# A change to a kernel

A Trainium2 kernel in Tile for eight cores. Each change is traced through the code before it is run; then its result is given, and at the end why.

## The inputs

From the reference program:

~~~python
D_MODEL = 1024
BATCH = 1
SEQ = 1024
DEPTH = 1
N_META = 16
ATTN_WIDTH = D_MODEL // 2
SSM_WIDTH = D_MODEL - ATTN_WIDTH
N_ATTN_HEADS = 4
QK_DIM = ATTN_WIDTH // N_ATTN_HEADS // 2
V_DIM = 2 * QK_DIM
ROT_DIM = QK_DIM // 4
ROPE_THETA = 500000.0
SSM_GROUP = 16
N_SSM_GROUPS = SSM_WIDTH // SSM_GROUP
SSM_STATE = 64
D_FF = -(-8 * D_MODEL // (3 * 256)) * 256
Q_BLOCK = 128
EPS = 1e-6
QK_COLS = N_ATTN_HEADS * QK_DIM
V_COLS = N_ATTN_HEADS * V_DIM
IN_COLS = 4 * QK_COLS + V_COLS + SSM_WIDTH
kernel_name = "hybrid_diffattn_s5_parallel_heads"
_first_inputs = setup_float32
_narrow_inputs = setup_float32
~~~

The reference program's inputs, by name, type and shape, before any split over the cores:

~~~text
x: bfloat16 [1, 1024, 1024]
meta: bfloat16 [16, 1024]
pre_mix_g: bfloat16 [1, 1024]
w_in: bfloat16 [1, 1024, 2048]
lambda_q1: bfloat16 [1, 64]
lambda_k1: bfloat16 [1, 64]
lambda_q2: bfloat16 [1, 64]
lambda_k2: bfloat16 [1, 64]
subln_g: bfloat16 [1, 128]
a_re: bfloat16 [1, 32, 64]
a_im: bfloat16 [1, 32, 64]
log_dt: bfloat16 [1, 32]
b_re: bfloat16 [1, 32, 64, 16]
b_im: bfloat16 [1, 32, 64, 16]
c_re: bfloat16 [1, 32, 16, 64]
c_im: bfloat16 [1, 32, 16, 64]
d_skip: bfloat16 [1, 512]
w_glu: bfloat16 [1, 512, 512]
b_glu: bfloat16 [1, 512]
ssm_out_g: bfloat16 [1, 512]
w_out: bfloat16 [1, 1024, 1024]
post_mix_g: bfloat16 [1, 1024]
pre_ffn_g: bfloat16 [1, 1024]
w_gate: bfloat16 [1, 1024, 2816]
w_up: bfloat16 [1, 1024, 2816]
w_down: bfloat16 [1, 2816, 1024]
post_ffn_g: bfloat16 [1, 1024]
~~~

## The kernel

This version passes the check below. Parts that the changes do not touch are left out, as marked.

~~~python
import math
import ml_dtypes
import numpy as np
import concourse.bass as bass
from concourse import mybir
from concourse.replica_groups import get_cc_xor_peer_info
BF = mybir.dt.bfloat16
F32 = mybir.dt.float32
ACT = mybir.ActivationFunctionType
ALU = mybir.AluOpType
AX = mybir.AxisListType
ALL8 = (("core_a", "core_b", "hbm"))
D = 1024
NM = 16
LP = 1040
EPS = 1e-6
DFF = 1408
NF = 11
NCH = 130
MAGIC = 12582912.0
NEG = -1.0e30
def input_shard_spec():
# ... lines 23 to 35 left out
def _const_a():
    c = np.zeros((128, 404), np.float32)
    c[:, 0:128] = np.eye(128)
    for n in range(64):
        c[64 + n, 128 + n] = 1.0
        c[n, 128 + 64 + n] = -1.0
    c[:, 256:385] = np.arange(1, 130)[None, :]
    c[:, 385:393] = np.arange(7, -1, -1)[None, :]
    c[:, 393:401] = np.arange(1, 9)[None, :]
    c[0:64, 401] = 1.0
    c[64:128, 401] = -1.0
    return c.astype(ml_dtypes.bfloat16)
def _const_b():
    c = np.zeros((128, 384), np.float32)
    q = np.arange(128)
    c[:, 0:128] = np.where(q[None, :] <= q[:, None], 0.0, NEG)
    c[:, 128:256] = np.where(q[:, None] <= q[None, :], 0.0, NEG)
    for i in range(8):
        for h in range(16):
            c[h, 256 + i * 16 + h] = 1.0
    return c.astype(ml_dtypes.bfloat16)
def _rope():
    pos = np.arange(LP, dtype=np.float32)
    inv = (500000.0 ** (-np.arange(0, 16, 2, dtype=np.float32) / 16)).astype(np.float32)
    ang = pos[None, :] * inv[:, None]
    cs = np.cos(ang)
    sn = np.sin(ang)
    both = np.stack([np.concatenate([cs, cs], 0), np.concatenate([-sn, sn], 0)], axis=1)
    return np.ascontiguousarray(both).astype(ml_dtypes.bfloat16)
def _selectors():
    c = np.zeros((128, 1376), np.float32)
    u = c[:, 0:480].reshape(128, 2, 240)
    y = c[:, 480:1376].reshape(128, 8, 112)
    for p in range(128):
        if p % 64 >= 32:
            u[p, (p // 16) % 2, 112 + p % 16] = 1.0
        y[p, p // 16, 48 + p % 16] = 1.0
    return c.astype(ml_dtypes.bfloat16)
def kernel(tc, ins, outs):
    nc = tc.nc
    out = outs[0]
    consts = [nc.inline_tensor(c, name=n) for n, c in (("ca_d", _const_a()), ("cb_d", _const_b()), ("rope_d", _rope()), ("sel_d", _selectors()))]
    with (
        tc.sbuf_pool(name="sb", bufs=1) as pool,
        tc.psum_pool(name="pp", bufs=1) as pp,
    ):
        _Kernel(nc, tc, ins, out, pool, pp, consts).run()
class _Kernel:
    def __init__(self, nc, tc, ins, out, pool, pp, consts):
        self.nc, self.tc, self.ins, self.out = nc, tc, ins, out
        self.pool, self.pp = pool, pp
        self.ca_d, self.cb_d, self.rope_d, self.sel_d = consts
        self.bulk = []
        self.gate = None
        self.qparts = {}
    def sb(self, shape, dt=BF, name=None, bufs=None, tag=None, keep=False):
        pool = self.pool if keep else self.cur
        kw = {}
        if bufs is not None:
            kw["bufs"] = bufs
        if tag is not None:
            kw["tag"] = tag
        return pool.tile(shape, dt, name=name, **kw)
    def bank(self):
        return self.pp.tile([128, 512], F32, name="mm", bufs=6)
    def warm(self, n, moving, bank=None):
        b = self.bank() if bank is None else bank
        for _ in range(n):
            self.nc.tensor.matmul(b[:], self.ident, moving, start=True, stop=True)
    def tbank(self):
        return self.pp.tile([128, 1024], BF, name="tp", bufs=2)
    def bulk_dma(self, out, in_):
        ins = self.nc.sync.dma_start(out=out, in_=in_)
        if self.gate is not None:
            self.tc.add_manual_dep(
                ins.ins, self.gate.ins.name,
                mybir.DependencyInfo(mybir.DependencyClass.Sync, mybir.DependencyReason.DATA),
                reason="after the attention exchange",
            )
            self.gate = None
        elif len(self.bulk) >= 2:
            self.tc.add_manual_dep(
                ins.ins, self.bulk[-2].ins.name,
                mybir.DependencyInfo(mybir.DependencyClass.Sync, mybir.DependencyReason.DATA),
                reason="few bulk loads in flight",
            )
        self.bulk.append(ins)
    def run(self):
        nc, tc, pool = self.nc, self.tc, self.pool
        sb = self.sb
        self.cur = pool
        self.ysend = sb([64, 8, 128], name="ysend")
        self.yrecv = sb([64, 8, 128], name="yrecv")
        self.osend = sb([128, 8, 128], name="osend")
        self.orecv = sb([128, 8, 128], name="orecv")
        self.h2 = sb([128, 2, 8, 128], name="h2")
        self.precv = sb([128, 1024], name="precv")
        self.fin = sb([128, 1024], name="fin")
        with tc.manual_schedule():
            group = [list(range(8))]
            with tc.sbuf_pool(name="early", bufs=1) as self.cur:
                with tc.collective(
                    replica_groups=group, shared_outs=[self.yrecv[:], self.orecv[:]], sems=2,
                ) as self.cc:
# ... lines 140 to 142 left out
                    self.glu()
            with tc.sbuf_pool(name="late", bufs=1, reuse_waits="tile") as self.cur:
                self.loads2()
                with tc.collective(
# ... lines 147 to 152 left out
    def loads(self):
        nc, ins, sb = self.nc, self.ins, self.sb
        V, P, A = nc.vector, nc.gpsimd, nc.scalar
        xs = [sb([128, 2, 1024], name="xi", bufs=4) for _ in range(4)]
        self.xs = xs
        wraw = sb([128, 8, 320], name="wraw")
# ... lines 159 to 166 left out
        A.dma_start(out=ca[:], in_=self.ca_d[:])
        self.ca = ca
        self.ident = ca[:, 0:128]
        self.swap = ca[:, 128:256]
        self.cidx = ca[:, 256:385]
# ... lines 172 to 180 left out
        A.dma_start(out=xm[:], in_=ins["meta"][:, :])
        gpre = sb([128, 8], name="gpre")
        A.dma_start(out=gpre[:], in_=ins["pre_mix_g"][0].rearrange("(k p) -> p k", p=128))
# ... lines 184 to 195 left out
        A.dma_start(out=b1[0:64], in_=ins["b_re"][0].rearrange("g p h -> p g h"))
        A.dma_start(out=b1[64:128], in_=ins["b_im"][0].rearrange("g p h -> p g h"))
# ... lines 198 to 288 left out
    def ssm_params_mm(self):
        nc, sb = self.nc, self.sb
        V = nc.vector
        dl = sb([4, 4], name="dl")
        V.tensor_scalar(dl[:], self.ident[0:4, 0:4], self.ldt[:], None, ALU.mult)
        ps = self.bank()
        id4 = self.ident[0:4, 0:4]
        for j in range(2):
            for d in range(2):
                nc.tensor.matmul(ps[d * 64:(d + 1) * 64, j * 4:j * 4 + 4], self.arow[:, j, :], id4, start=True, stop=True)
        nc.tensor.matmul(ps[:, 8:12], self.ones[0:4, :], dl[:], start=True, stop=True)
        self.pa_ps = ps
    def ssm_params_pa(self):
        sb = self.sb
        V = self.nc.vector
        pa = sb([128, 12], F32, name="pa")
        V.tensor_copy(pa[:], self.pa_ps[:, 0:12])
        self.pa = pa
        sgn = sb([128, 1], F32, name="sgn")
        V.tensor_copy(sgn[:], self.ca[:, 401:402])
        self.sgn = sgn
    def ssm_params_c_mm(self):
        nc, sb = self.nc, self.sb
        A = nc.scalar
        pb = self.bank()
        nc.tensor.matmul(pb[:, 0:64], self.swap, self.b1[:].rearrange("p a b -> p (a b)"), start=True, stop=True)
        cnr, cni = self.cn[:, 0], self.cn[:, 1]
        id64 = self.ident[0:64, 0:64]
        for o, (lo, hi) in ((64, (cnr, cnr)), (128, (cni, cni)), (192, (cnr, cni))):
            nc.tensor.matmul(pb[0:64, o:o + 64], lo, id64, start=True, stop=True)
            nc.tensor.matmul(pb[64:128, o:o + 64], hi, id64, start=True, stop=True)
        self.pb = pb
    def ssm_params_c_ev(self):
        sb = self.sb
        A = self.nc.scalar
# ... lines 324 to 334 left out
        self.cm, self.cc2, self.cs2 = cm, cc2, cs2
    def ssm_params_d(self):
        pd = self.bank()
        self.nc.tensor.matmul(pd[:, 0:4], self.rep16, self.dsk[:], start=True, stop=True)
        dcol = self.sb([128, 4], F32, name="dcol")
        self.nc.scalar.copy(dcol[:], pd[:, 0:4])
        self.dcol = dcol
    def ssm_params_a(self):
        nc, sb = self.nc, self.sb
        P = nc.gpsimd
        pa = self.pa
        are, aim = pa[:, 0:4], pa[:, 4:8]
# ... lines 347 to 358 left out
        kk = sb([128, 2, 4, 16], F32, name="kk")
        P.tensor_scalar(kk[:], turn[:], MAGIC, MAGIC, ALU.add, ALU.subtract)
        P.tensor_tensor(turn[:], turn[:], kk[:], ALU.subtract)
        den = sb([128, 4], F32, name="den")
        t4 = sb([128, 4], F32, name="t4")
# ... lines 364 to 367 left out
        self.marg, self.turn, self.are, self.aim = marg, turn, are, aim
    def ssm_params_dt(self):
        dt = self.sb([128, 4], F32, name="dt")
        self.nc.scalar.activation(dt[:], self.pa[:, 8:12], ACT.Exp)
        self.dt = dt
    def ssm_params_mag(self):
        nc, sb = self.nc, self.sb
        A = nc.scalar
        mag = sb([128, 4, 16], F32, name="mag")
        A.activation(mag[:], self.marg[:], ACT.Exp)
        self.mag = mag
    def ssm_params_act(self):
        nc, sb = self.nc, self.sb
        A = nc.scalar
        sc = sb([128, 2, 4, 16], F32, name="sc")
        A.activation(sc[:], self.turn[:], ACT.Sin, scale=6.2831845)
        self.sc = sc
    def ssm_params_a2(self):
        nc, sb = self.nc, self.sb
        P = nc.gpsimd
        V = nc.vector
        mag, turn, sc, are, aim = self.mag, self.turn, self.sc, self.are, self.aim
# ... lines 390 to 404 left out
        P.tensor_tensor(t6[:], nr[:], aim, ALU.mult)
        P.tensor_tensor(fi[:], fi[:], t6[:], ALU.subtract)
        self.fr, self.fi = fr, fi
        self.pre, self.pim = pre, pim
    def ssm_params_a2b(self, rden):
        P = self.nc.gpsimd
        P.tensor_tensor(self.fr[:], self.fr[:], rden[:], ALU.mult)
        P.tensor_tensor(self.fi[:], self.fi[:], rden[:], ALU.mult)
    def ssm_params_a3(self):
        sb = self.sb
        P = self.nc.gpsimd
# ... lines 416 to 420 left out
        bb2 = sb([128, 4, 16], F32, name="bb2")
        tb = sb([128, 4, 16], F32, name="tb")
        tb2 = sb([128, 4, 16], F32, name="tb2")
        P.tensor_tensor(bb[:], frb, b1[:], ALU.mult)
        P.tensor_tensor(tb[:], fib, b2[:], ALU.mult)
        P.tensor_tensor(bb[:], bb[:], tb[:], ALU.subtract)
        P.tensor_tensor(bb2[:], frb, b2[:], ALU.mult)
        P.tensor_tensor(tb2[:], fib, b1[:], ALU.mult)
        P.tensor_tensor(bb2[:], bb2[:], tb2[:], ALU.add)
        self.bbs = (bb, bb2)
    def ssm_params_z(self, gs):
        nc, sb = self.nc, self.sb
        P = nc.gpsimd
        mag, pre, pim = self.mag, self.pre, self.pim
        bb, bb2 = self.bbs
        Z = self.Z
        if 0 in gs:
            self.z1 = sb([128, 4, 8, 16], F32, name="z1", tag="s512", bufs=2)
            self.z2 = sb([128, 4, 8, 16], F32, name="z2", tag="s512", bufs=2)
        z1, z2 = self.z1, self.z2
        s3 = [128, 8, 16]
        for g in gs:
            P.tensor_tensor(z1[:, g], pre[:, g, 0:8].unsqueeze(2).broadcast_to(s3), bb[:, g].unsqueeze(1).broadcast_to(s3), ALU.mult)
            P.tensor_tensor(z2[:, g], pim[:, g, 0:8].unsqueeze(2).broadcast_to(s3), bb2[:, g].unsqueeze(1).broadcast_to(s3), ALU.mult)
    def ssm_params_z2a(self):
        self.nc.gpsimd.tensor_tensor(self.Z[:, :, 0:8, :], self.z1[:], self.z2[:], ALU.subtract)
    def ssm_params_z2(self):
        nc, sb = self.nc, self.sb
        P = nc.gpsimd
        mag, pre, pim = self.mag, self.pre, self.pim
        dg = sb([128, 4, 128], name="dg")
        P.tensor_tensor(
            dg[:], self.ident.unsqueeze(1).broadcast_to([128, 4, 128]),
            self.dcol[:].unsqueeze(2).broadcast_to([128, 4, 128]), ALU.mult,
        )
        self.dg = dg
        PA = sb([128, 4, 8], F32, name="PA")
        PB = sb([128, 4, 8], F32, name="PB")
        P.tensor_copy(PA[0:64], pre[0:64, :, 8:16])
        P.tensor_copy(PA[64:128], pim[64:128, :, 8:16])
        P.tensor_copy(PB[0:64], pim[0:64, :, 8:16])
        P.tensor_copy(PB[64:128], pre[64:128, :, 8:16])
        self.PA, self.PB = PA, PB
    def ssm_rot(self):
        nc, sb = self.nc, self.sb
        V, A = nc.vector, nc.scalar
        C2PI = 6.2831845
        rot = sb([128, 4, 129], F32, name="rot")
        kr = sb([128, 4, 129], F32, name="kr")
        cb = self.cidx.unsqueeze(1).broadcast_to([128, 4, 129])
        V.tensor_tensor(rot[:], self.turn[:, 0, :, 15:16].broadcast_to([128, 4, 129]), cb, ALU.mult)
        V.tensor_scalar(kr[:], rot[:], MAGIC, MAGIC, ALU.add, ALU.subtract)
        self.rot, self.kr = rot, kr
    def ssm_rot2(self):
        nc, sb = self.nc, self.sb
        V, A = nc.vector, nc.scalar
        C2PI = 6.2831845
        rot, kr = self.rot, self.kr
        V.tensor_tensor(rot[:], rot[:], kr[:], ALU.subtract)
        V.scalar_tensor_tensor(kr[:], rot[:], -1.0, rot[:], ALU.mult, ALU.max)
        rsin = sb([128, 4, 129], F32, name="rsin")
        rcos = sb([128, 4, 129], F32, name="rcos")
        A.activation(rsin[:], rot[:], ACT.Sin, scale=C2PI)
        A.activation(rcos[:], kr[:], ACT.Sin, scale=-C2PI, bias=self.halfpi[:])
        self.rsin, self.rcos = rsin, rcos
        A.copy(self.rho[:, :, 1:129], self.mag[:, :, 15:16].broadcast_to([128, 4, 128]))
    def ssm_params_e(self):
        nc, sb = self.nc, self.sb
        A = nc.scalar
        Zf = self.Z[:].rearrange("p g i h -> p g (i h)")
        E = sb([128, 4, 2, 128], name="E")
        for gp in range(2):
            pe = self.bank()
            for gg in range(2):
                g = gp * 2 + gg
                for s in range(2):
                    rhs = self.ident if s == 0 else self.swap
                    nc.tensor.matmul(pe[:, (gg * 2 + s) * 128:(gg * 2 + s + 1) * 128], Zf[:, g, 0:128], rhs, start=True, stop=True)
            A.copy(E[:, gp * 2:gp * 2 + 2].rearrange("p a b c -> p (a b c)"), pe[:])
        self.E = E
    def ssm_params_t(self):
        nc, sb = self.nc, self.sb
        A = nc.scalar
        Zf = self.Z[:].rearrange("p g i h -> p g (i h)")
        tp = self.bank()
        for g in range(4):
            nc.tensor.matmul(tp[:, g * 128:(g + 1) * 128], self.ident, self.dg[:, g], start=True, stop=False, skip_group_check=True)
            for j in range(8):
                nc.tensor.matmul(
                    tp[:, g * 128 + j * 16:g * 128 + j * 16 + 16],
                    Zf[:, g, (7 - j) * 16:(7 - j) * 16 + 128],
                    self.cm[:, g * 16:(g + 1) * 16], start=False, stop=True, skip_group_check=True,
                )
        T = sb([128, 4, 128], name="T")
        A.copy(T[:].rearrange("p a b -> p (a b)"), tp[:])
        self.T = T
    def ssm_params_c(self):
        nc, sb = self.nc, self.sb
        P = nc.gpsimd
        cim, cre, PA, PB = self.cc2, self.cs2, self.PA, self.PB
        s3 = [128, 8, 16]
        G = sb([128, 4, 8, 16], name="G")
        ga = sb([128, 4, 8, 16], F32, name="ga", tag="s512", bufs=2)
        gb = sb([128, 4, 8, 16], F32, name="gb", tag="s512", bufs=2)
        for g in range(4):
            gs = slice(g * 16, (g + 1) * 16)
            P.tensor_tensor(ga[:, g], PA[:, g].unsqueeze(2).broadcast_to(s3), cre[:, gs].unsqueeze(1).broadcast_to(s3), ALU.mult)
            P.tensor_tensor(gb[:, g], PB[:, g].unsqueeze(2).broadcast_to(s3), cim[:, gs].unsqueeze(1).broadcast_to(s3), ALU.mult)
        P.tensor_tensor(G[:], ga[:], gb[:], ALU.subtract)
        self.G = G
    def ssm_params_g2(self):
        nc, sb = self.nc, self.sb
        pg = self.bank()
        nc.tensor.matmul(pg[:], self.swap, self.G[:].rearrange("p g a b -> p (g a b)"), start=True, stop=True)
        G2 = sb([128, 4, 8, 16], name="G2")
        nc.scalar.copy(G2[:].rearrange("p g a b -> p (g a b)"), pg[:])
        self.G2 = G2
    def lam_a(self):
        nc, sb = self.nc, self.sb
        V = nc.vector
        lt = sb([1, 2, 64], F32, name="lt")
        lv = self.lam[:].rearrange("p (a b) c -> p a b c", b=2)
        nc.gpsimd.tensor_tensor(lt[:], lv[:, :, 0, :], lv[:, :, 1, :], ALU.mult)
        ls = sb([1, 2], F32, name="ls")
        lj = sb([1, 64], F32, name="lj")
        for j in range(2):
            nc.scalar.activation(lj[:], lt[:, j], ACT.Copy, accum_out=ls[:, j:j + 1])
        self.ls = ls
    def lam_b(self):
        nc, sb = self.nc, self.sb
        le = sb([1, 2], F32, name="le")
        nc.scalar.activation(le[:], self.ls[:], ACT.Exp)
        nl = sb([1, 1], F32, name="nl")
        nc.vector.scalar_tensor_tensor(nl[:], le[:, 1:2], -0.2, le[:, 0:1], ALU.add, ALU.subtract)
        self.nl = nl
    def lam_c(self):
        nc, sb = self.nc, self.sb
        pl = self.bank()
        nc.tensor.matmul(pl[:, 0:1], self.onesf[:], self.nl[:], start=True, stop=True)
        nlam = sb([128, 1], F32, name="nlam", keep=True)
        nc.vector.tensor_copy(nlam[:], pl[:, 0:1])
        self.nlam = nlam
    def early(self):
        nc, sb = self.nc, self.sb
        V, A, P = nc.vector, nc.scalar, nc.gpsimd
# ... lines 566 to 575 left out
        U = sb([128, 4, NCH], name="U")
        self.qT, self.kT, self.vt, self.U, self.ut = qT, kT, vt, U, ut
        junk = sb([128, 1024], name="junk", keep=True)
        self.junk = junk
        ssh = [sb([128, 5], F32, name="ssh", bufs=2) for _ in range(2)]
        V.memset(ssh[0][:, 4:5], 1.0)
        rh = [sb([128, 5], F32, name="rh", bufs=2) for _ in range(2)]
        rhl = [sb([128, 2, 5], name="rhl", bufs=2) for _ in range(2)]
        ssm_ = ssh[0][0:NM, 4:5]
        rm = rh[0][0:NM, 4:5]
        rml = rhl[0][0:NM, :, 4]
        Z = sb([128, 4, 15, 16], name="Z")
        V.memset(Z[:], 0.0)
        self.Z = Z
        rho = sb([128, 4, 129], F32, name="rho")
        V.memset(rho[:, :, 0:1], 0.0)
        self.rho = rho
        def xtile(i):
            return self.xs[i // 2][:, i % 2, :]
        def scaled(dst, src, n):
            V.tensor_tensor(wl[:, :, dst:dst + n], raw[:, :, src:src + n], gb.broadcast_to([128, 8, n]), ALU.mult)
        def square(i):
            A.activation(junk[:], xtile(i), ACT.Square, scale=1.0 / 32, accum_out=ssh[i // 4][:, i % 4:i % 4 + 1])
        def flip(xi, n, col, ev=True):
            tp = self.tbank()
            for k in range(8):
                nc.tensor.transpose(tp[:, k * 128:k * 128 + n], xi[:, k * 128:(k + 1) * 128], self.ident[0:n, 0:n])
            flips[col] = tp, n
            if ev:
                evac_col(col)
        flips = {}
        def evac_col(col):
            tp, n = flips[col]
            V.tensor_copy(xT[:, :, col:col + n], tp[:].rearrange("p (k c) -> p k c", c=128)[:, :, 0:n])
        def evac(i):
            evac_col(NM + i * 128)
        def flip_tile(i, ev=True):
            flip(xtile(i), 128, NM + i * 128, ev)
        def rstd_of(ss, r, w):
            P.tensor_scalar(r, ss, EPS, None, ALU.add)
            P.tensor_tensor(r, r, self.mhalf[0:r.shape[0], 0:w], ALU.pow)
        def rstd_x(h):
            n = 4 if h else 5
            rstd_of(ssh[h][:, 0:n], rh[h][:, 0:n], n)
        def split(h):
            n = 4 if h else 5
            V.tensor_copy(rhl[h][:, 0, 0:n], rh[h][:, 0:n])
            V.tensor_tensor(rhl[h][:, 1, 0:n], rh[h][:, 0:n], rhl[h][:, 0, 0:n], ALU.subtract)
        def proj_mm(ps, s, col, n):
            for k in range(8):
                nc.tensor.matmul(ps, wl[:, k, s:s + 128], xT[:, k, col:col + n], start=(k == 0), stop=(k == 7))
        def turned(p1, p2, col, n):
            t1 = sb([128, 512], name="t1", bufs=2)
            t2 = sb([128, 512], name="t2", bufs=2)
            V.tensor_tensor(t1[:, 0:n], p1, self.cos[:, col:col + n], ALU.mult)
            V.tensor_tensor(t2[:, 0:n], p2, self.sin[:, col:col + n], ALU.mult)
            V.tensor_tensor(t1[:, 0:n], t1[:, 0:n], t2[:, 0:n], ALU.add)
            return t1
        def rope(t, p2, R, col, n):
            rs = sb([128, 512], F32, name="rs", bufs=2)
            A.copy(rs[:, 0:n], R)
            V.tensor_tensor(ut[:, col:col + n], p2, rs[:, 0:n], ALU.mult)
            V.tensor_tensor(kT[0:64, col:col + n], t[64:128, 0:n], R[64:128, 0:n], ALU.mult)
            if col >= NM:
                V.tensor_tensor(qT[0:64, col - NM:col - NM + n], t[0:64, 0:n], R[0:64, 0:n], ALU.mult)
        def rows(ps, h, i, w):
            src = rhl[h][:, :, i] if w == 128 else rml
            for j in range(2):
                n = src.shape[0]
                nc.tensor.matmul(ps, src[:, j:j + 1].broadcast_to([n, 128]), self.ident[0:n, 0:n], start=(j == 0), stop=(j == 1))
        def proj_meta():
            b = self.bank()
            rows(b[:, 0:NM], None, None, NM)
            proj_mm(b[:, NM:2 * NM], 0, 0, NM)
            proj_mm(b[:, 2 * NM:3 * NM], 128, 0, NM)
            p2_ = b[:, 2 * NM:3 * NM]
            rope(turned(b[:, NM:2 * NM], p2_, 0, NM), p2_, b[:, 0:NM], 0, NM)
        def r_rows(h):
            R = self.bank()
            for i in range(4):
                rows(R[:, i * 128:(i + 1) * 128], h, i, 128)
            return R
        def p_half(h, s, warm=0):
            p = self.bank()
            self.warm(warm, self.xs[0][:, 0, 0:512], p)
            proj_mm(p[:], s, NM + h * 512, 512)
            return p
        def vproj_mm(h):
            ps = self.bank()
            self.vps = ps
            for a in range(4):
                for k in range(8):
                    c = NM + h * 512 + a * 128
                    nc.tensor.matmul(ps[:, a * 128:(a + 1) * 128], xT[:, k, c:c + 128], wl[:, k, 256:384], start=(k == 0), stop=(k == 7))
        def vproj_ev(h):
            ps = self.vps
            for a in range(4):
                A.activation(vt[:, 1 + h * 4 + a, 0:128], ps[:, a * 128:(a + 1) * 128], ACT.Copy, scale=rh[h][:, a:a + 1])
        def vproj_meta():
            ps = self.bank()
            for k in range(8):
                nc.tensor.matmul(ps[0:NM, 0:128], xT[:, k, 0:NM], wl[:, k, 256:384], start=(k == 0), stop=(k == 7))
            A.activation(vt[0:NM, 0, 0:128], ps[0:NM, 0:128], ACT.Copy, scale=rm)
        def chunked():
            uv = ut[:].rearrange("p (c j) -> p j c", j=8)
            for gp in range(2):
                pu = self.bank()
                b = 64 * gp
                for gg in range(2):
                    for j in range(8):
                        nc.tensor.matmul(
                            pu[:, gg * NCH:(gg + 1) * NCH], self.selu[b:b + 64, gg, (7 - j) * 16:(7 - j) * 16 + 128],
                            uv[b:b + 64, j, :], start=(j == 0), stop=(j == 7),
                        )
                A.copy(U[:, gp * 2:gp * 2 + 2, :], pu[:, 0:2 * NCH].rearrange("p (g c) -> p g c", c=NCH))
        flip_tile(0, ev=False)
        self.ssm_params_mm()
        self.ssm_params_pa()
        square(0)
        A.activation(junk[0:NM, :], self.xm[:], ACT.Square, scale=1.0 / 32, accum_out=ssm_)
        self.ssm_params_dt()
        evac(0)
        flip_tile(1)
        flip(self.xm[:], NM, 0)
        square(1)
        scaled(128, 8, 8)
        scaled(136, 0, 8)
        scaled(192, 72, 8)
        scaled(200, 64, 8)
        scaled(0, 0, 128)
        self.ssm_params_a()
        self.ssm_params_mag()
        square(2)
        square(3)
        self.ssm_params_act()
        rstd_x(0)
        self.ssm_params_a2()
        flip_tile(2)
        flip_tile(3)
        rden = sb([128, 4], F32, name="rden")
        V.reciprocal(rden[:], self.den[:])
        self.ssm_params_a2b(rden)
        self.ssm_params_c_mm()
        self.ssm_params_c_ev()
        self.ssm_params_a3()
        square(4)
        flip_tile(4)
        flip_tile(5)
        p1a = p_half(0, 0)
        square(5)
        square(6)
        square(7)
        self.ssm_params_z((0, 1))
        rstd_x(1)
        self.ssm_params_z((2, 3))
        self.ssm_params_z2a()
        split(0)
        scaled(160, 128, 32)
        scaled(224, 160, 32)
        self.ssm_rot()
        flip_tile(6)
        flip_tile(7)
        p2a = p_half(0, 128)
        R0 = r_rows(0)
        ta = turned(p1a[:], p2a[:], NM, 512)
        p1b = p_half(1, 0)
        rope(ta, p2a[:], R0[:], NM, 512)
        split(1)
        p2b = p_half(1, 128)
        R1 = r_rows(1)
        tb = turned(p1b[:], p2b[:], NM + 512, 512)
        proj_meta()
        rope(tb, p2b[:], R1[:], NM + 512, 512)
        scaled(256, 192, 128)
        self.ssm_params_d()
        self.ssm_params_z2()
        self.qmax_tile(0, defer=True)
        self.qmax_tile(1, defer=True)
        chunked()
        self.ssm_params_e()
        vproj_meta()
        vproj_mm(0)
        self.qmax_reduce(0)
        self.qmax_reduce(1)
        self.ssm_rot2()
        self.ssm_params_c()
        self.qmax_tile(2)
        self.qmax_tile(3)
        self.ssm_states()
        vproj_ev(0)
        self.qmax_rows(0)
        self.ssm_params_t()
        self.ssm_params_g2()
        self.ssm_scan()
        self.probs(0)
        self.probs(1)
        self.qmax_tile(4)
        self.qmax_tile(5, defer=True)
        vproj_mm(1)
        vproj_ev(1)
        self.ssm_out()
        self.qmax_reduce(5)
        self.qmax_tile(6)
        self.ssm_gelu_half(0)
        self.qmax_tile(7)
        self.ssm_gelu_half(1)
        self.ssm_send()
        self.qmax_rows(1)
        self.attend_pair(0)
        self.lam_a()
        self.lam_b()
        self.attend_pair(1)
        self.probs(2)
        self.lam_c()
        self.probs(3, {2: 4, 4: 5})
        self.attend(3)
        cc = self.cc
        inc = cc.remote_dma_broadcast_einops(self.orecv[:], self.osend[:], remote_sem=cc.sems[1], rearrange="R p S f -> S p R f")
        cc.wait_inc(cc.sems[1], inc, acquire=[self.orecv[:]])
        self.glu_z()
    def ssm_states(self):
        nc, sb = self.nc, self.sb
        V = nc.vector
        U, E = self.U, self.E
        vr = sb([128, 4, 129], F32, name="vr")
        vr2 = sb([128, 4, 129], F32, name="vr2")
        for gp in range(2):
            for s, tab, dst in ((0, self.rcos, vr), (1, self.rsin, vr2)):
                ps = self.bank()
                for gg in range(2):
                    g = gp * 2 + gg
                    nc.tensor.matmul(ps[:, gg * 129:(gg + 1) * 129], E[:, g, s, :], U[:, g, 0:129], start=True, stop=True)
                V.tensor_tensor(dst[:, gp * 2:gp * 2 + 2, :], ps[:, 0:258].rearrange("p (a b) -> p a b", b=129), tab[:, gp * 2:gp * 2 + 2, :], ALU.mult)
        self.vr, self.vr2 = vr, vr2
    def ssm_scan(self):
        nc, sb = self.nc, self.sb
        V = nc.vector
        vr, vr2 = self.vr, self.vr2
        V.tensor_tensor(vr[:], vr[:], vr2[:], ALU.add)
        w = sb([128, 4, 129], F32, name="w")
        V.tensor_tensor_scan(
            w[:].rearrange("p a b -> p (a b)"), self.rho[:].rearrange("p a b -> p (a b)"),
            vr[:].rearrange("p a b -> p (a b)"), 0.0, ALU.mult, ALU.add,
        )
        XA = sb([128, 4, 128], name="XA")
        XB = sb([128, 4, 128], name="XB")
        nc.gpsimd.tensor_tensor(XA[:], w[:, :, 1:129], self.rcos[:, :, 1:129], ALU.mult)
        V.tensor_tensor(XB[:], w[:, :, 1:129], self.rsin[:, :, 1:129], ALU.mult)
        self.XA, self.XB = XA, XB
    def ssm_out(self):
        nc, sb = self.nc, self.sb
        V, A = nc.vector, nc.scalar
        U, XA, XB = self.U, self.XA, self.XB
        yp = self.bank()
        for g in range(4):
            o = yp[:, g * 128:(g + 1) * 128]
            nc.tensor.matmul(o, self.T[:, g, :], U[:, g, 2:130], start=True, stop=False)
            nc.tensor.matmul(o, self.G[:, g].rearrange("p a b -> p (a b)"), XA[:, g, :], start=False, stop=False)
            nc.tensor.matmul(o, self.G2[:, g].rearrange("p a b -> p (a b)"), XB[:, g, :], start=False, stop=True)
        ys = sb([128, 4, 128], name="ys")
        A.copy(ys[:].rearrange("p a b -> p (a b)"), yp[:])
        self.ys = ys
    def ssm_gelu_half(self, hf):
        nc = self.nc
        ys = self.ys
        yo = self.bank()
        for j in range(8):
            ov = yo[0:64, :].rearrange("p (c j) -> p j c", j=8)[:, j, :]
            for g in range(4):
                nc.tensor.matmul(
                    ov, self.sely[:, j, (3 - g) * 16:(3 - g) * 16 + 64], ys[:, g, hf * 64:(hf + 1) * 64],
                    start=(g == 0), stop=(g == 3),
                )
        nc.scalar.activation(self.ysend[:, hf * 4:hf * 4 + 4, :].rearrange("p a b -> p (a b)"), yo[0:64, :], ACT.Gelu)
    def ssm_send(self):
        cc = self.cc
        inc = cc.remote_dma_broadcast_einops(self.yrecv[:], self.ysend[:], remote_sem=cc.sems[0], rearrange="R p S f -> S p R f")
        cc.wait_inc(cc.sems[0], inc, acquire=[self.yrecv[:]])
    def qmax_tile(self, i, defer=False):
        nc = self.nc
        qT, kT = self.qT, self.kT
        K = NM + 128 * (i + 1)
        parts = []
        for lo in range(0, K, 512):
            hi = min(K, lo + 512)
            ps = self.bank()
            dlo = max(lo, K - 128)
            diag = dlo < hi
            if diag:
                nc.tensor.matmul(
                    ps[:, dlo - lo:hi - lo], self.ident, self.mq[:, dlo - (K - 128):hi - (K - 128)],
                    start=True, stop=False, skip_group_check=True,
                )
            nc.tensor.matmul(
                ps[:, 0:hi - lo], qT[:, i * 128:(i + 1) * 128], kT[:, lo:hi],
                start=not diag, stop=True, skip_group_check=diag,
            )
            parts.append(ps[:, 0:hi - lo])
        self.qparts[i] = parts
        if not defer:
            self.qmax_reduce(i)
    def qmax_reduce(self, i):
        V = self.nc.vector
        if i % 4 == 0:
            self.negm = self.sb([128, 4], name="negm", bufs=2)
        parts = self.qparts[i]
        col = self.negm[:, i % 4:i % 4 + 1]
        if len(parts) == 1:
            V.tensor_reduce(col, parts[0], AX.X, ALU.max, negate=True)
            return
        mx = self.sb([128, 4], F32, name="mx", bufs=4)
        for c, p in enumerate(parts):
            V.tensor_reduce(mx[:, c:c + 1], p, AX.X, ALU.max)
        V.tensor_reduce(col, mx[:, 0:len(parts)], AX.X, ALU.max, negate=True)
    def qmax_rows(self, half, warm=0):
        nc = self.nc
        pm = self.bank()
        self.warm(warm, self.xs[0][:, 0, 0:512], pm)
        for t in range(4):
            nc.tensor.matmul(pm[0:1, t * 128:(t + 1) * 128], self.negm[:, t:t + 1], self.ident, start=True, stop=True)
        dst = self.qT[64:65, half * 512:(half + 1) * 512]
        if half:
            nc.vector.tensor_copy(dst, pm[0:1, :])
        else:
            nc.scalar.copy(dst, pm[0:1, :])
    def probs(self, grp, between={}):
        nc, sb = self.nc, self.sb
        A = nc.scalar
        qT, kT = self.qT, self.kT
        a, b = grp * 2, grp * 2 + 1
        q0 = grp * 256
        pt = sb([128, 8, 256], name="pt", bufs=2)
        ptm = sb([NM, 256], name="ptm", bufs=2)
        pmeta = self.bank()
        nc.tensor.matmul(pmeta[0:NM, 0:256], kT[:, 0:NM], qT[:, q0:q0 + 256], start=True, stop=True)
        A.activation(ptm[:], pmeta[0:NM, 0:256], ACT.Exp, scale=0.125)
        for j0 in range(0, b + 1, 2):
            ps = self.bank()
            for jj in range(2):
                j = j0 + jj
                kk = kT[:, NM + j * 128:NM + (j + 1) * 128]
                o = jj * 256
                if j >= a:
                    nc.tensor.matmul(ps[:, o:o + 128], self.ident, self.mk, start=True, stop=False, skip_group_check=True)
                if j < b:
                    nc.tensor.matmul(ps[:, o:o + 256], kk, qT[:, q0:q0 + 256], start=j < a, stop=True, skip_group_check=j >= a)
                else:
                    nc.tensor.matmul(ps[:, o:o + 128], kk, qT[:, q0 + 128:q0 + 256], start=False, stop=True, skip_group_check=True)
            n = 512 if j0 + 1 < b else 384
            A.activation(
                pt[:, j0:j0 + 2, :].rearrange("p a b -> p (a b)")[:, 0:n], ps[:, 0:n], ACT.Exp, scale=0.125,
            )
            if j0 in between:
                self.attend_tile(between[j0])
        if not hasattr(self, "pts"):
            self.pts = {}
        self.pts[grp] = (pt, ptm)
    def attend(self, grp):
        self.attend_tile(grp * 2)
        self.attend_tile(grp * 2 + 1)
    def attend_pair(self, grp):
        nc, sb = self.nc, self.sb
        V = nc.vector
        vt = self.vt
        pt, ptm = self.pts[grp]
        b = grp * 2 + 1
        po = self.bank()
        for t in range(2):
            i = grp * 2 + t
            o_ = po[:, t * 129:t * 129 + 129]
            nc.tensor.matmul(o_, ptm[:, t * 128:(t + 1) * 128], vt[0:NM, 0, :], start=True, stop=False)
            for j in range(i + 1):
                o = 0 if j == b else t * 128
                nc.tensor.matmul(o_, pt[:, j, o:o + 128], vt[:, 1 + j, :], start=False, stop=(j == i))
        rl = sb([128, 2], F32, name="rl2", bufs=2)
        pv = po[:, 0:258].rearrange("p (t c) -> p t c", c=129)
        V.reciprocal(rl[:], pv[:, :, 128])
        V.tensor_tensor(
            self.osend[:, grp * 2:grp * 2 + 2, :], pv[:, :, 0:128],
            rl[:].unsqueeze(2).broadcast_to([128, 2, 128]), ALU.mult,
        )
    def attend_tile(self, i, X=None):
        nc, sb = self.nc, self.sb
        V = nc.vector
# ... lines 960 to 963 left out
        po = self.bank()
        nc.tensor.matmul(po[:, 0:129], ptm[:, t * 128:(t + 1) * 128], vt[0:NM, 0, :], start=True, stop=False)
        for j in range(i + 1):
            o = 0 if j == b else t * 128
            nc.tensor.matmul(po[:, 0:129], pt[:, j, o:o + 128], vt[:, 1 + j, :], start=False, stop=(j == i))
        rl = sb([128, 1], F32, name="rl", bufs=4)
        V.reciprocal(rl[:], po[:, 128:129])
        if X is None:
            self.last_o = V.tensor_scalar(self.osend[:, i, :], po[:, 0:128], rl[:], None, ALU.mult)
        else:
            X.activation(self.osend[:, i, :], po[:, 0:128], ACT.Copy, scale=rl[:])
    def glu_z(self):
        nc, sb = self.nc, self.sb
        V, A, P = nc.vector, nc.scalar, nc.gpsimd
        yt = self.tbank()
        for s in range(8):
            nc.tensor.transpose(yt[:, s * 64:(s + 1) * 64], self.yrecv[:, s, :], self.ident[0:64, 0:64])
        zp = self.bank()
        nc.tensor.matmul(zp[:], self.ones[0:1, :], self.bg[:], start=True, stop=False)
        for s in range(8):
            nc.tensor.matmul(zp[:], self.yrecv[:, s, :], self.wglu[:, s, :], start=False, stop=(s == 7))
        th = sb([128, 512], F32, name="th")
        A.activation(th[:], zp[:], ACT.Tanh, scale=0.5)
# ... lines 987 to 995 left out
    def glu(self):
        nc, sb = self.nc, self.sb
        V, A, P = nc.vector, nc.scalar, nc.gpsimd
# ... lines 999 to 1004 left out
        for k in range(4):
            nc.tensor.transpose(tp[:, k * 128:(k + 1) * 128], yn[:, k * 128:(k + 1) * 128], self.ident)
        self.warm(4, self.wo[:, 0, 0:512])
        ynT = sb([128, 4, 128], name="ynT", keep=True)
# ... lines 1009 to 1013 left out
    def heads(self):
        sb = self.sb
        V, A = self.nc.vector, self.nc.scalar
        ov = self.orecv[:].rearrange("p (h b) v -> p h b v", b=2)
        od = sb([128, 4, 128], F32, name="od", keep=True)
        so = sb([128, 4], F32, name="so", keep=True)
        for j in range(2):
            c = slice(j * 2, j * 2 + 2)
            V.scalar_tensor_tensor(od[:, c], ov[:, c, 1, :], self.nlam[:], ov[:, c, 0, :], ALU.mult, ALU.add)
            for k in range(j * 2, j * 2 + 2):
                A.activation(self.junk[:, k * 128:(k + 1) * 128], od[:, k], ACT.Square, scale=128 ** -0.5, accum_out=so[:, k:k + 1])
        self.od, self.so = od, so
    def mix(self):
        nc, sb = self.nc, self.sb
        V, A, P = nc.vector, nc.scalar, nc.gpsimd
# ... lines 1029 to 1031 left out
        def from_y(ks):
            for k in ks:
                for hf in range(2):
                    nc.tensor.matmul(ms[hf][:], self.ynT[:, k - 4, :], self.wo[:, k, hf * 512:(hf + 1) * 512], start=(k == 4), stop=False)
        from_y((4, 5))
        wb = self.bank()
        od, so = self.od, self.so
        on = sb([128, 4, 128], name="on")
# ... lines 1040 to 1043 left out
        for j in range(2):
# ... lines 1045 to 1047 left out
            for k in range(j * 2, j * 2 + 2):
                nc.tensor.transpose(tp[:, k * 128:(k + 1) * 128], on[:, k, :], self.ident)
            o_, i_ = onT[:, c].rearrange("p a b -> p (a b)"), tp[:, j * 256:j * 256 + 256]
            if j:
# ... lines 1052 to 1055 left out
        for hf, ks in ((0, (0, 1)), (1, (0, 1)), (0, (2, 3)), (1, (2, 3))):
            for k in ks:
                nc.tensor.matmul(ms[hf][:], onT[:, k, :], self.wo[:, k, hf * 512:(hf + 1) * 512], start=False, stop=(k == 3))
        self.warm(6, self.wo[:, 0, 0:512], wb)
        hres = sb([128, 1024], F32, name="hres")
# ... lines 1061 to 1072 left out
        for hf in range(2):
            for k in range(hf * 4, hf * 4 + 4):
                nc.tensor.transpose(tp[:, k * 128:(k + 1) * 128], hn[:, k * 128:(k + 1) * 128], self.ident)
            V.tensor_tensor(
                self.h2[:, 0, hf * 4:hf * 4 + 4], tp[:, hf * 512:hf * 512 + 512].rearrange("p (k c) -> p k c", c=128),
# ... lines 1078 to 1081 left out
    def rstd2(self, s, name):
        r = self.sb([128, 1], F32, name="r2" + name)
        self.nc.scalar.activation(r[:], s[:, 1:2], ACT.Sqrt, bias=s[:, 2:3])
        self.nc.vector.reciprocal(r[:], r[:])
        return r
    def sq_half(self, src, s, hf):
        A = self.nc.scalar
        A.activation(self.junk[:, hf * 512:hf * 512 + 512], src, ACT.Square, scale=1.0 / 32, accum_out=s[:, hf:hf + 1])
        if hf == 0:
            A.activation(s[:, 2:3], s[:, 0:1], ACT.Identity, bias=self.epsc[:])
    def residual(self, banks, gain, base, out, mg, name):
        nc = self.nc
        V, A = nc.vector, nc.scalar
        s = self.sb([128, 3], F32, name="s2" + name)
        for hf in range(2):
            c = slice(hf * 512, hf * 512 + 512)
            self.sq_half(banks[hf][:], s, hf)
            V.tensor_tensor(mg[:, c], banks[hf][:], gain[:, c], ALU.mult)
        r = self.rstd2(s, name)
        for hf in range(2):
            c = slice(hf * 512, hf * 512 + 512)
            V.scalar_tensor_tensor(out[:, c], mg[:, c], r[:], base[:, c], ALU.mult, ALU.add)
    def pair_send(self, dst, src, sem):
        tc, cc = self.tc, self.cc
        for arm in tc.SwitchCoreId([mybir.EngineType.Pool], n=256):
            peer = get_cc_xor_peer_info(arm.logical % 128, 1, node_id_4=arm.node_id_4)
            cc.remote_dma(
                dst, src, remote_sem=sem, pid=peer.peer_pid,
                routing_id=peer.peer_routing_id, dma_engine_mask=peer.peer_dma_mask,
            )
            cc.wait_inc(sem, bin(peer.peer_dma_mask).count("1"), acquire=[dst])
    def ffn(self):
        nc, sb = self.nc, self.sb
        V, A, P = nc.vector, nc.scalar, nc.gpsimd
        f = sb([128, NF, 2, 128], name="f")
        h2 = self.h2
        NOWN = 6
        banks = {}
        def gate_up(t, s):
            if t not in banks:
                banks[t] = self.bank()
            bv = banks[t][:].rearrange("p (w s c) -> p w s c", w=2, s=2)
            for j, w in enumerate((self.wg, self.wu)):
                for k in range(8):
                    o = bv[:, j] if s is None else bv[:, j, s]
                    mv = h2[:, :, k, :] if s is None else h2[:, s, k, :]
                    nc.tensor.matmul(o, w[:, k, t * 128:(t + 1) * 128], mv, start=(k == 0), stop=(k == 7))
        def act(t):
            b = banks[t]
            g = sb([128, 256], name="g", bufs=3)
            A.activation(g[:], b[:, 0:256], ACT.Silu)
            V.tensor_tensor(f[:, t].rearrange("p a b -> p (a b)"), b[:, 256:512], g[:], ALU.mult)
# ... lines 1134 to 1143 left out
        for hf in range(2):
# ... lines 1145 to 1148 left out
            self.pair_send(self.precv[:, c], self.psend[:, c], self.cc.sems[(1, 6)[hf]])
        pm = [self.bank(), self.bank()]
        for hf in range(2):
            for t in range(NF):
                nc.tensor.matmul(pm[hf][:], f[:, t, 0, :], self.wd[:, t, hf * 512:(hf + 1) * 512], start=(t == 0), stop=False)
            nc.tensor.matmul(pm[hf][:], self.ident, self.precv[:, hf * 512:(hf + 1) * 512], start=False, stop=True)
        ft = sb([128, 1024], F32, name="ft")
        self.residual(pm, self.p2g, self.hres, self.fin, ft, "f")
    def finish(self):
        nc, tc, cc = self.nc, self.tc, self.cc
        gath = self.gath
        NP = 4
        W = 1024 // NP
# ... lines 1162 to 1186 left out
~~~

## The check

Each version is built for the chip and then run in the instruction-level simulator with its race detector on. The run must end, and the outputs must be finite and agree with the reference within bounds. A version can fail by a data race, a semaphore race, a deadlock, NaN or inf, wrong values, a read of memory that it has not written, or a refusal by the build. The simulator fills memory that was never written with NaN and refuses most reads of bytes that still belong to an earlier tile. Tile gives a tile its slot at its first write; tiles of one tag take their slots in the order in which the code first writes them, while other ready work may be reordered; a deadlock over slots is found when the kernel is built.

## Change 1, to the kernel above

~~~diff
--- before.py
+++ after.py
@@ -473,11 +473,11 @@
         self.rot, self.kr = rot, kr
     def ssm_rot2(self):
         nc, sb = self.nc, self.sb
-        V, A = nc.vector, nc.scalar
+        A = nc.scalar
         C2PI = 6.2831845
         rot, kr = self.rot, self.kr
-        V.tensor_tensor(rot[:], rot[:], kr[:], ALU.subtract)
-        V.scalar_tensor_tensor(kr[:], rot[:], -1.0, rot[:], ALU.mult, ALU.max)
+        nc.gpsimd.tensor_tensor(rot[:], rot[:], kr[:], ALU.subtract)
+        A.activation(kr[:], rot[:], ACT.Abs)
         rsin = sb([128, 4, 129], F32, name="rsin")
         rcos = sb([128, 4, 129], F32, name="rcos")
         A.activation(rsin[:], rot[:], ACT.Sin, scale=C2PI)
@@ -624,10 +624,12 @@
         def proj_mm(ps, s, col, n):
             for k in range(8):
                 nc.tensor.matmul(ps, wl[:, k, s:s + 128], xT[:, k, col:col + n], start=(k == 0), stop=(k == 7))
-        def turned(p1, p2, col, n):
+        def turned(p1, p2, col, n, mid=None):
             t1 = sb([128, 512], name="t1", bufs=2)
             t2 = sb([128, 512], name="t2", bufs=2)
             V.tensor_tensor(t1[:, 0:n], p1, self.cos[:, col:col + n], ALU.mult)
+            if mid is not None:
+                mid()
             V.tensor_tensor(t2[:, 0:n], p2, self.sin[:, col:col + n], ALU.mult)
             V.tensor_tensor(t1[:, 0:n], t1[:, 0:n], t2[:, 0:n], ALU.add)
             return t1
@@ -688,14 +690,14 @@
                             uv[b:b + 64, j, :], start=(j == 0), stop=(j == 7),
                         )
                 A.copy(U[:, gp * 2:gp * 2 + 2, :], pu[:, 0:2 * NCH].rearrange("p (g c) -> p g c", c=NCH))
-        flip_tile(0, ev=False)
+        flip_tile(0)
+        flip_tile(1, ev=False)
         self.ssm_params_mm()
         self.ssm_params_pa()
         square(0)
         A.activation(junk[0:NM, :], self.xm[:], ACT.Square, scale=1.0 / 32, accum_out=ssm_)
         self.ssm_params_dt()
-        evac(0)
-        flip_tile(1)
+        evac(1)
         flip(self.xm[:], NM, 0)
         square(1)
         scaled(128, 8, 8)
@@ -727,8 +729,6 @@
         square(7)
         self.ssm_params_z((0, 1))
         rstd_x(1)
-        self.ssm_params_z((2, 3))
-        self.ssm_params_z2a()
         split(0)
         scaled(160, 128, 32)
         scaled(224, 160, 32)
@@ -740,52 +740,52 @@
         ta = turned(p1a[:], p2a[:], NM, 512)
         p1b = p_half(1, 0)
         rope(ta, p2a[:], R0[:], NM, 512)
+        self.ssm_rot2()
+        self.ssm_params_z((2, 3))
+        self.ssm_params_z2a()
         split(1)
+        self.ssm_params_d()
         p2b = p_half(1, 128)
         R1 = r_rows(1)
-        tb = turned(p1b[:], p2b[:], NM + 512, 512)
+        tb = turned(p1b[:], p2b[:], NM + 512, 512, mid=lambda: scaled(256, 192, 128))
         proj_meta()
+        self.ssm_params_z2()
+        vproj_mm(0)
         rope(tb, p2b[:], R1[:], NM + 512, 512)
-        scaled(256, 192, 128)
-        self.ssm_params_d()
-        self.ssm_params_z2()
-        self.qmax_tile(0, defer=True)
-        self.qmax_tile(1, defer=True)
+        vproj_ev(0)
+        self.qmax_tile(0)
+        self.qmax_tile(1)
+        self.ssm_params_e()
         chunked()
-        self.ssm_params_e()
+        self.qmax_tile(2)
+        self.ssm_params_c()
+        self.ssm_states()
+        self.qmax_tile(3, defer=True)
         vproj_meta()
-        vproj_mm(0)
-        self.qmax_reduce(0)
-        self.qmax_reduce(1)
-        self.ssm_rot2()
-        self.ssm_params_c()
-        self.qmax_tile(2)
-        self.qmax_tile(3)
-        self.ssm_states()
-        vproj_ev(0)
+        self.ssm_params_t()
+        self.qmax_tile(4, defer=True)
+        self.ssm_scan()
+        self.lam_a()
+        self.qmax_reduce(3)
+        self.qmax_reduce(4)
+        self.ssm_params_g2()
         self.qmax_rows(0)
-        self.ssm_params_t()
-        self.ssm_params_g2()
-        self.ssm_scan()
+        self.ssm_out()
+        vproj_mm(1)
+        self.ssm_gelu_half(0)
+        self.qmax_tile(5)
+        self.ssm_gelu_half(1)
+        self.ssm_send()
+        vproj_ev(1)
+        self.qmax_tile(6)
+        self.qmax_tile(7)
         self.probs(0)
         self.probs(1)
-        self.qmax_tile(4)
-        self.qmax_tile(5, defer=True)
-        vproj_mm(1)
-        vproj_ev(1)
-        self.ssm_out()
-        self.qmax_reduce(5)
-        self.qmax_tile(6)
-        self.ssm_gelu_half(0)
-        self.qmax_tile(7)
-        self.ssm_gelu_half(1)
-        self.ssm_send()
+        self.lam_b()
         self.qmax_rows(1)
         self.attend_pair(0)
-        self.lam_a()
-        self.lam_b()
+        self.probs(2)
         self.attend_pair(1)
-        self.probs(2)
         self.lam_c()
         self.probs(3, {2: 4, 4: 5})
         self.attend(3)
~~~

### Trace

1. The diff by hunk.
 - `ssm_rot2`: the subtract on `rot` moves from the vector to the gpsimd engine; `kr` comes from `ACT.Abs` on the scalar engine. All operands are SBUF F32 [128,4,129].
 - `turned`: a callback `mid` runs between the two products.
 - Start of `early`: tile 0 is flipped and evacuated at once, tile 1 is flipped with `ev=False` and evacuated later (tag "tp", 2 slots).
 - `ssm_params_z((2, 3))` and `z2a` move after `rope(ta, ...)`, as does `ssm_rot2`.
 - The long block: `ssm_params_d`, `z2`, the `vproj_*`, `qmax_*`, `ssm_*`, `lam_*` and `probs` calls are reordered. Buffers concerned are tag "mm" (6 banks), `negm` (2 slots), `mx` (4 slots), `s512` (2 slots), `pt`/`ptm` (2 slots) and `self.vps`.

2. `ssm_rot2`. `rot` and `kr` are written in `ssm_rot`, which still runs before `p2a`, so both are complete tiles before the move. The gpsimd operands are SBUF, so its lack of a PSUM port is not touched. The old result was max(-rot, rot), which is |rot|; `A.activation(kr[:], rot[:], ACT.Abs)` gives the same. `rcos` then reads `kr`, `rsin` reads `rot`, and `rho` takes `self.mag`, written by `ssm_params_mag` far above; `rho` itself is made before. The write of `kr` follows the subtract's read of it through a Tile dependency. This closes with the value unchanged.

3. The flips. "tp" has two slots. Tile 0 takes one, and `evac_col` copies it on the vector queue immediately. Tile 1 takes the other, and `evac(1)` finds `flips[144]`. `flip(self.xm[:], NM, 0)` needs the slot of tile 0, whose copy is already earlier on the vector queue. `pa` copies come between the evacuations and wait only for the matmuls of `ssm_params_mm`, which follow the transposes on the tensor queue. No cycle is formed.

4. `mid`. `scaled(256, 192, 128)` writes `wl[:, :, 256:384]`. The first readers are now `vproj_mm(0)` and later `vproj_meta`; both are after `tb = turned(...)`. Projections at 0 and 128 read `wl` columns 0 to 255 only. No overlap.

5. The moved parameter parts. `ssm_params_d` writes `dcol` before `ssm_params_z2` reads it. `z2` writes `dg`, `PA` and `PB`; their readers `ssm_params_t` and `ssm_params_c` come later. `z1` and `z2` hold the two `s512` slots until `z2a`, which is on gpsimd ahead of the first write of `ga`. `ssm_params_e` reads `Z` after `z2a`. `ssm_states` reads `E`, `U`, `rcos` and `rsin`, all made earlier in the new order. `ssm_out` finds `T`, `G`, `G2`, `XA` and `XB`. Every name here has its writer.

6. `self.vps`. The order is `vproj_mm(0)`, `vproj_ev(0)`, then `vproj_meta` with its local `ps`, then `vproj_mm(1)` and `vproj_ev(1)`. No half is overwritten before its evacuation, and `vt` tiles 5 to 8 exist before `probs(3, {2: 4, 4: 5})` calls `attend_tile`.

7. Could the 6 "mm" banks cause a cycle? The tight point is the deferred pair. `qmax_tile(3)` has K = 16 + 512 = 528, so two banks; `vproj_meta` one; `ssm_params_t` one; `qmax_tile(4)` has K = 656, so two. That is 6 live at most. Banks of `ssm_states` are released by vector products placed before. `ssm_params_g2` then asks for a seventh, after `qmax_reduce(3)` and `qmax_reduce(4)` have been issued on the vector queue; the earlier scalar copies also free their banks. The vector queue at that point holds `ssm_scan`, which waits for `vr`, `vr2` and `rho`, not for a new bank. No deadlock appears.

8. `negm`. The allocation is in `qmax_reduce`:
 `if i % 4 == 0: self.negm = self.sb([128, 4], name="negm", bufs=2)`
 and the reader is `qmax_rows`, through the attribute: `lhsT = self.negm[:, t:t + 1]` for t = 0 to 3. Does each reader see the right tile? Old order: reduces 2 and 3, `qmax_rows(0)`, then `qmax_tile(4)`. New order:
 - `qmax_tile(0)`: reduce at i = 0 creates tile N0 and writes column 0.
 - `qmax_tile(1)` and `qmax_tile(2)`: columns 1 and 2 of N0.
 - `qmax_tile(3, defer=True)` and `qmax_tile(4, defer=True)`: scores only, in `qparts`.
 - `qmax_reduce(3)`: 528 columns, two parts, column 3 of N0 written.
 - `qmax_reduce(4)`: 4 % 4 == 0, so `self.negm` becomes N1; column 0 of N1 is written.
 - `ssm_params_g2()`, then `qmax_rows(0)`.
 So `qmax_rows(0)` reads N1. Could a line between restore N0? `ssm_params_g2` does not touch `negm`, and no other printed line sets it. N0 is never read.

9. What N1 holds at that read. Columns 1, 2 and 3 are written by reduces 5, 6 and 7, which come from `qmax_tile(5)`, `qmax_tile(6)` and `qmax_tile(7)`, all after `qmax_rows(0)` in the code. Tile's dependency from a read to a later write only holds the write back, so those writes cannot supply the values. The matmuls for t = 1, 2, 3 therefore read columns with no earlier write to N1. If N1 has a fresh slot, these bytes are the simulator's NaN fill; if it has N0's slot, they still belong to the earlier tile, which the simulator refuses. Column 0 carries the negated maximum of query tile 4 rather than tile 0.

10. What follows. `nc.scalar.copy(dst, pm[0:1, :])` puts the row into `qT[64:65, 0:512]`; with a NaN fill columns 128 to 511 are NaN, and `probs(0)` would exponentiate them into `pt`. So NaN would be the downstream sign of the same unwritten read only if that read were let through.

11. Remaining places. `qmax_rows(1)` comes after reduce 7, with N1 complete. `mx` has 4 slots, used one per multi-part reduce and consumed directly. `probs(2)` before `attend_pair(1)`: `pt` has two slots, group 0's is released by `attend_pair(0)`, which precedes it. `lam_a`, `lam_b`, `lam_c` stay in order. The left-out lines of `attend_tile` and `ssm_params_c_ev` do not decide the finding.

12. Weighing. The only fault found is certain on every schedule: `qmax_reduce(4)` rebinds `self.negm` before `qmax_rows(0)`, so three columns are read that were never written. Forecast: a failure met first as a read of unwritten bytes, with NaN as the alternative label for its consequence.

Verdict before the run: it reads memory that it has not written, or goes out of bounds (chance of passing: 3 in 100).

### Result

The version read memory that it had not written, or went out of bounds.

~~~text
concourse.bass_interp.WorkerFailure: Worker process crashed during simulation: 1 (exit code 1), 2 (exit code 1), 3 (exit code 1), 4 (exit code 1), 5 (exit code 1), 6 (exit code 1), 7 (exit code 1), 8 (exit code 1)
Worker 1 raised RuntimeError: Attempt to read data for sbuf tensor negm_766 (id: 125) accessed memory that's uninitialized
(The other workers' errors are in this exception's `raised`, and on stderr.)
~~~

## Trying a fix

Steps 8 and 9 already found this. The message's `negm_766` (id 125) fits N1, the tile that `qmax_reduce(4)` binds before `qmax_rows(0)` reads it; worker 1 stops there, and all 8 workers crashed. `qmax_rows(0)` has to come before that reduce.

~~~diff
--- before.py
+++ after.py
@@ -768,7 +768,7 @@
         self.lam_a()
         self.qmax_reduce(3)
-        self.qmax_reduce(4)
         self.ssm_params_g2()
         self.qmax_rows(0)
+        self.qmax_reduce(4)
         self.ssm_out()
         vproj_mm(1)
~~~

`qmax_rows(0)` now reads N0 after all four column writes, and N1 starts afterwards in the second `negm` slot. The two banks of tile 4 do not stay live longer: on the vector queue its reduce still follows that of tile 3. `qmax_reduce(3)` frees two for `ssm_params_g2` and `qmax_rows(0)`; `ssm_out` and `vproj_mm(1)` can take those of `vproj_meta` and `ssm_params_t`. The moved reduce precedes `ssm_gelu_half(0)`, so six banks suffice. A hidden fault elsewhere in the reordering remains a small risk. Chance of passing: 89 in 100.

The patched version passed the check.

The pass confirms that `qmax_rows(0)` before `qmax_reduce(4)` cures the fault and that six banks suffice; the patched version was not run on a chip. No run tested the other moved calls one by one. The early reduce of tile 4 is not given up: on the vector queue it still follows that of tile 3, so the hold on its two banks does not change. `self.vps` is rebound the same way, but each `vproj_ev` precedes the next `vproj_mm`, so it needs no mending.

## Why change 1 failed

The simulator refuses an ordinary matmul's read of bytes that were never written, and a wait cannot mend a Python attribute that names another tile. In the passing kernel order protected the lines: `self.qmax_rows(0)` stood before `self.qmax_tile(4)`. A chip would take wrong values too (not run): query tile 4's maximum for tile 0, and undefined bytes for tiles 1 to 3, into the exponent.

The trace in hindsight. The forecast was right. Steps 8 and 9 decided it, and both the message and the pass of the patched version bear them out; the message does not name the columns.

Step 10 is false in part: "columns 128 to 511 are NaN, and `probs(0)` would exponentiate them". `probs(0)` reads only `qT[:, 0:256]` of the queries, so it would meet columns 128 to 255; 256 to 511 fall to `probs(1)`.

Step 9's open choice, "if it has N0's slot", does not change the finding: in either slot three columns of N1 are unwritten at the read, and the message says uninitialized. The other counts, 528, 656 and six banks, recompute correctly.

To carry over. When a change reorders calls that pass a tile through one Python attribute, list every rebinding of that attribute between each writer and its reader, and check that the reader still gets the tile its writers filled.
